# A change to a kernel

A Trainium2 kernel in raw Bass. Each change is traced through the code before it is run; then its result is given, and at the end why.

## The inputs

From the reference program:

~~~python
D_MODEL = 2048
BATCH = 1
SEQ = 256
DEPTH = 2
EXPAND = 2
W_MIX = EXPAND * D_MODEL
W_CONV = W_MIX // 2
CONV_GROUPS = 16
CONV_WIDTH = 3
N_RET_HEADS = 8
W_RET = W_MIX - W_CONV
RET_DV = W_RET // N_RET_HEADS
RET_DK = RET_DV // 2
W_QK = N_RET_HEADS * RET_DK
RET_CHUNK = 128
ROPE_THETA = 10000.0
NORM_EPS = 1e-6
W_IN_SPLITS = (W_CONV, W_CONV, W_CONV, W_CONV, W_QK, W_QK, W_RET, W_RET)
W_IN_TOTAL = sum(W_IN_SPLITS)
kernel_name = "hybrid_shortconv_retention_parallel_heads"
_drawn_inputs = setup_inputs
def setup_inputs(seed: int = 0) -> dict:
    key = jax.random.key(seed)
    ks = jax.random.split(key, 12)
    f32 = jnp.float32
    x = jax.random.normal(ks[0], (BATCH, SEQ, D_MODEL), f32)
    c = jax.random.normal(ks[1], (BATCH, D_MODEL), f32)
    offset = jax.random.randint(ks[2], (BATCH, 1), 0, 1024, dtype=jnp.int32)
    positions = jnp.arange(SEQ, dtype=jnp.int32)[None, :] + offset
    norm_pre = 1.0 + 0.05 * jax.random.normal(ks[3], (DEPTH, D_MODEL), f32)
    norm_post = 1.0 + 0.05 * jax.random.normal(ks[4], (DEPTH, D_MODEL), f32)
    w_ada = 0.1 * D_MODEL ** -0.5 * jax.random.normal(ks[5], (DEPTH, D_MODEL, 3 * D_MODEL), f32)
    b_ada = 0.01 * jax.random.normal(ks[6], (DEPTH, 3 * D_MODEL), f32)
    w_in = D_MODEL ** -0.5 * jax.random.normal(ks[7], (DEPTH, D_MODEL, W_IN_TOTAL), f32)
    conv_w = CONV_WIDTH ** -0.5 * jax.random.normal(ks[8], (DEPTH, CONV_WIDTH, W_CONV), f32)
    gn_gain = 1.0 + 0.05 * jax.random.normal(ks[9], (DEPTH, W_RET), f32)
    w_out = W_MIX ** -0.5 * jax.random.normal(ks[10], (DEPTH, W_MIX, D_MODEL), f32)
    return {"x": x, "c": c, "positions": positions, "norm_pre": norm_pre, "norm_post": norm_post,
            "w_ada": w_ada, "b_ada": b_ada, "w_in": w_in, "conv_w": conv_w,
            "gn_gain": gn_gain, "w_out": w_out}
def setup_inputs(seed=0):
    import zlib
    import numpy as np
    out = dict(_drawn_inputs(seed))
    spreads = {}
    factors = {'norm_pre': 6.423, 'norm_post': 8.0, 'b_ada': 3.971, 'gn_gain': 200.0}
    for name, (base, spread) in spreads.items():
        noise = np.random.default_rng([zlib.crc32(name.encode()), seed]).standard_normal(out[name].shape)
        drawn = base * np.exp(spread * noise) if base else spread * noise
        out[name] = __import__('jax').numpy.asarray(drawn.astype(out[name].dtype))
    for name, factor in factors.items():
        out[name] = (out[name] * factor).astype(out[name].dtype)
    return out
~~~

## The kernel

This version passes the check below. Parts that the changes do not touch are left out, as marked.

~~~python
import math
from contextlib import ExitStack
import numpy as np
import concourse.bass as bass
from concourse import mybir
F32 = mybir.dt.float32
F32R = mybir.dt.float32r
I32 = mybir.dt.int32
ALU = mybir.AluOpType
ACT = mybir.ActivationFunctionType
P = 128
D = 2048
S = 256
LAYERS = 2
KT = D // P
NT = S // P
W_CONV = 2048
HEADS = 8
DK, DV = 128, 256
W_QK = HEADS * DK
CONV_K = 3
EPS = 1e-6
COL_GB, COL_GC, COL_U, COL_G = 0, W_CONV, 2 * W_CONV, 3 * W_CONV
COL_Q = 4 * W_CONV
COL_V = COL_Q + 2 * W_QK
COL_GR = COL_V + HEADS * DV
BLK = 512
TILES = BLK // P
CK = 4
GROUPS = KT // CK
SLOTS = 4
QK, VV, GC, UU, GB, GG, GR = range(7)
BLOCKS = 7
TURNS = 4
CH_TURN = BLOCKS * GROUPS
CH_OUT = (2 * D // (CK * P)) * (D // BLK)
OUT_CH = 2 * D // (CK * P)
CH_LAYER = TURNS * CH_TURN + CH_OUT
POOL_G = 3
SQUARE_ORDER = (0, 1, 3, 2)
LEAD = 4
COL = 32
ADA_START = 8
ADA_TURN = (3, 1)
Z_TURN = 26
Z_OUT = D // P
Z_LAYER = TURNS * Z_TURN + Z_OUT
LO_TURN = 24
LO_LAYER = TURNS * LO_TURN + Z_OUT
PRM_B, PRM_PRE, PRM_POST, PRM_GN, PRM_C, PRM_CW = 0, 96, 128, 160, 192, 208
PRM = 304
def ada_before(layer):
    n = ADA_TURN[layer] * GROUPS
    at = [0] * (CH_TURN + LEAD)
    for i in range(n):
        at[LEAD + 1 + (i * (CH_TURN - LEAD)) // n] += 1
    return at
def mod_points(layer):
    return (GC, GB, GR) if layer == 0 else (GR,)
def build(nc, x, c, positions, norm_pre, norm_post, w_ada, b_ada, w_in, conv_w, gn_gain, w_out,
          consts, decay, out):
    ctx = ExitStack()
    with ctx:
        def sb(name, shape, dt=F32):
            return ctx.enter_context(nc.sbuf_tensor(name, shape, dt))
        def sem(name):
            return ctx.enter_context(nc.semaphore(name))
        xT = sb("xT", [P, KT, S])
        H = sb("H", [P, KT, 2 * S], F32R)
# ... lines 70 to 105 left out
        Z = [ctx.enter_context(nc.psum_tensor(f"Z{t}", [P, 2 * S], F32)) for t in range(4)]
        SC = [ctx.enter_context(nc.psum_tensor(f"SC{t}", [P, 2 * S], F32)) for t in range(2)]
        IN = [ctx.enter_context(nc.psum_tensor(f"IN{t}", [P, 2 * S], F32)) for t in range(2)]
# ... lines 109 to 142 left out
        s_mm = sem("ada_summed")
        s_mod = sem("mod_done")
        s_o = sem("o_squared")
        s_gp = sem("gate_gain_done")
# ... lines 147 to 178 left out
        def hold(eng, name):
            eng.sem_inc(s_held[name], 1)
        class Steps:
            def __init__(self, eng, s):
                self.eng, self.s, self.n, self.turn, self.per = eng, s, 0, None, 0
            def then(self, ins):
                ins.then_inc(self.s, 1)
                self.n += 1
                self.last = self.n if self.turn is None else self.n + self.turn * self.per
            def wait(self):
                self.eng.wait_ge(self.s, self.last)
            def loop(self, turn, per):
                self.turn, self.per, self.at = turn, per, self.n
            def end(self, turns):
                assert self.n - self.at == self.per, (self.n - self.at, self.per)
                self.n += self.per * (turns - 1)
                self.turn = None
        def stage_pos(layer, j, w):
            base = ADA_START * GROUPS
            for earlier in range(layer):
                base += TURNS * (CH_TURN + ADA_TURN[earlier] * GROUPS) + CH_OUT
            return base + w + sum(ada_before(layer)[:w + 1]) + j * (CH_TURN + ADA_TURN[layer] * GROUPS)
        def start_pos(w):
            return GROUPS * (ADA_START - LEAD + 1) + w * (GROUPS + 1)
        def start_ada_pos(k, kc):
            return GROUPS * k + kc + max(0, k - (ADA_START - LEAD))
        def out_pos(layer, nb, w):
            return stage_pos(layer, TURNS, 0) + OUT_CH * nb + w
        def ck(layer, j, w):
            return CH_LAYER * layer + w + j * CH_TURN
        def ck_out(layer, nb, w):
            return CH_LAYER * layer + TURNS * CH_TURN + w + nb * OUT_CH
        def z_at(layer, j, b):
            return 4 + Z_LAYER * layer + 4 * b - (2 if b > VV else 0) + j * Z_TURN
        def zlo_at(layer, j, b):
            return LO_LAYER * layer + 4 * b - (4 if b > VV else 0) + j * LO_TURN
        def z_out(layer, nb):
            return 4 + Z_LAYER * layer + TURNS * Z_TURN + nb * 4
        def zlo_out(layer, nb):
            return LO_LAYER * layer + TURNS * LO_TURN + nb * 4
        def ada_no(layer, j, m):
            return ADA_START + (TURNS * ADA_TURN[0] if layer else 0) + m + j * ADA_TURN[layer]
        def row_bank(k):
            return Z[2 + k] if k < 2 else (IN[0], SC[1])[k % 2]
        def ada_bank(b):
            return SC[1] if b == GC else IN[1]
        def out_banks(g):
            return (Z[0:2], Z[2:4], SC, Z[0:2])[g]
        ADA_WHAT = (((0, 2), (1, 1), (1, 0)), ((1, 2),))
        @block.sync
        def _(sp):
            def load(slot, pos, dst, src, first=False):
                if not first:
                    sp.wait_ge(s_used, pos - SLOTS + 1)
                    hold(sp, "sp")
                sp.dma_start(dst, src).then_inc(s_stage[slot], 16)
            def rows(w, kc):
                return w[kc * CK * P:(kc + 1) * CK * P, :].rearrange("(a p) n -> p a n", p=P)
# ... lines 237 to 248 left out
            def load_qk(l, j, kc, slot):
                dst, src = stage[:, slot, :, :], rows(w_in[l, :, :], kc)
                sp.dma_start(dst[:, :, 0:2 * DK], src[:, :, bass.ds(j * 2 * DK + COL_Q, 2 * DK)])\
                    .then_inc(s_stage[slot], 16)
                sp.dma_start(dst[:, :, 2 * DK:], src[:, :, bass.ds(j * 2 * DK + COL_Q + W_QK, 2 * DK)])\
                    .then_inc(s_k[kc], 16)
            pos = 0
            for k in range(ADA_START):
                g, part = k // 2, 1 - k % 2
                for kc in range(GROUPS + (1 if k >= ADA_START - LEAD else 0)):
                    first_w = k - (ADA_START - LEAD)
                    if pos >= SLOTS:
                        if pos - SLOTS in [start_pos(w) for w in range(LEAD)]:
                            sp.wait_ge(s_used, GROUPS * ADA_START + first_w)
                        else:
                            old = pos - SLOTS - sum(start_pos(w) < pos - SLOTS for w in range(LEAD))
                            sp.wait_ge(s_adapart, old + 1)
                    if kc == GROUPS:
# ... lines 267 to 276 left out
                    pos += 1
            sp.wait_ge(s_adapart, GROUPS * ADA_START)
            sp.dma_start(dec[:, :, :], decay[0, :, :, :]).then_inc(s_dec, 16)
            def turn(l, j, first=0):
                before = ada_before(l)
                ada = 0
                for w in range(first, CH_TURN):
                    for i in range(before[w]):
                        al, part = ADA_WHAT[l][ada // GROUPS]
                        rel = stage_pos(l, 0, w) - before[w] + i
                        p = stage_pos(l, j, w) - before[w] + i
                        load(rel % SLOTS, p, stage[:, rel % SLOTS, :, :],
                             rows(w_ada[al, :, :], ada % GROUPS)[:, :, bass.ds(j * BLK + part * D, BLK)])
                        ada += 1
                    slot, p = stage_pos(l, 0, w) % SLOTS, stage_pos(l, j, w)
                    b, kc = divmod(w, GROUPS)
                    if b == QK:
                        sp.wait_ge(s_used, p - SLOTS + 1)
                        hold(sp, "sp")
                        load_qk(l, j, kc, slot)
                    else:
                        col = {VV: COL_V, GR: COL_GR, GC: COL_GC, UU: COL_U, GB: COL_GB, GG: COL_G}[b]
                        load(slot, p, stage[:, slot, :, :],
                             rows(w_in[l, :, :], kc)[:, :, bass.ds(j * BLK + col, BLK)])
                    if w == CH_TURN - 4:
                        sp.wait_ge(s_p, 2 * TURNS * l + 2 + 2 * j)
                        hold(sp, "sp")
                        sp.dma_start(dec[:, :, :], decay[bass.ds(j + 1, 1), :, :, :]
                                     .rearrange("o p h s -> p (o h) s")).then_inc(s_dec, 16)
            for l in range(LAYERS):
                if l == 0:
                    turn(0, 0, first=LEAD)
                with sp.Fori(1 if l == 0 else 0, TURNS) as j:
                    turn(l, j)
# ... lines 311 to 323 left out
        def _(act):
            def split(slot, value, w, n, block=GROUPS):
                parity = w % 2
                act.wait_ge(s_stage[slot], value)
                for h in range(2):
                    act.wait_ge(s_pe, 4 * n + (4 if h or w % block == 1 else 2))
                    nc.scalar.copy(w_hi[:, 2 * parity + h, :, :],
                                   stage[:, slot, 2 * h:2 * h + 2, :]).then_inc(s_hi, 1)
            def z_low(pe, t, zlo, z):
                act.wait_ge(s_pe, pe)
                act.wait_ge(s_z, z)
                nc.scalar.copy(lo_sb[:, t % 2, :], Z[t][:, S:2 * S]).then_inc(s_zlo, 1)
            def ada_hi(k):
                act.wait_ge(s_acc, k + 1)
                act.wait_ge(s_mm, k)
                nc.scalar.copy(acc_hi[:, :], acc[:, :]).then_inc(s_ahi, 1)
            def x_squares(base, k):
                for i, g in enumerate(SQUARE_ORDER):
                    if k and g == POOL_G:
                        act.wait_ge(s_xp, k)
                    else:
                        act.wait_ge(s_xn, base + g + 1)
                    if i >= 2:
                        act.wait_ge(s_xsum, KT * k + 4 * (i - 1))
                    nc.scalar.activation((bufA, bufB)[i % 2][:, :, :], xT[:, 4 * g:4 * g + 4, :],
                                         ACT.Square).then_inc(s_xsq, 1)
            def h_hi(l, g):
                for t in range(4):
                    k = 4 * g + t
                    act.wait_ge(s_hf, KT * l + k + 1)
                    nc.scalar.activation(H[:, k, 0:S], (bufA, bufB)[g % 2][:, t, :], ACT.Identity,
                                         bias=mod[:, 48 * l + k:48 * l + k + 1]).then_inc(s_hhi, 1)
            act.dma_start(bufC[:, 0, :].bitcast(I32),
                          positions.rearrange("a s -> (a s)").partition_broadcast(P)).then_inc(s_pos, 16)
            act.wait_ge(s_tpc, 4)
            nc.scalar.activation(c_cols[:, :, 0], prm[:, PRM_C:PRM_C + KT], ACT.Silu).then_inc(s_cs, 1)
            nc.scalar.activation(c_silu[:, :], prm[:, PRM_C:PRM_C + KT], ACT.Silu).then_inc(s_cs, 1)
            for g in range(GROUPS):
                for i in range(2):
                    act.wait_ge(s_tp, 3 + 2 * g + i + 1)
                    nc.scalar.copy(xT[:, 4 * g + 2 * i:4 * g + 2 * i + 2, :],
                                   (SC, IN)[g % 2][i][:, :].rearrange("p (t s) -> p t s", t=2)).then_inc(s_xc, 1)
            act.wait_ge(s_xc, 2 * GROUPS)
            act.sem_inc(s_xn, GROUPS)
            def first_split(l, w):
                p = stage_pos(l, 0, w) if l else start_pos(w)
                act.wait_ge(s_k[w], 16 * ((TURNS + 1) * l + 1))
                split(p % SLOTS, 16 * (p // SLOTS + 1), w, ck(l, 0, w))
            x_squares(0, 0)
            ada_hi(0)
            ada_hi(1)
            h_hi(0, 0)
            act.wait_ge(s_tab, 1)
            nc.scalar.activation(sin_t[:, :], bufC[:, 1, :], ACT.Sin).then_inc(s_sin, 1)
            nc.scalar.activation(cos_t[:, :], bufC[:, 1, :], ACT.Sin, scale=0.5).then_inc(s_sin, 1)
            for k in range(2, ADA_START):
                ada_hi(k)
                if ADA_START - LEAD <= k < ADA_START - 1:
                    first_split(0, k - (ADA_START - LEAD))
                if k % 2:
                    h_hi(0, k // 2)
            for l in range(LAYERS):
                before = ada_before(l)
                span = CH_TURN + ADA_TURN[l] * GROUPS
                if l:
                    for g in range(GROUPS):
                        h_hi(l, g)
                for w in range(LEAD - 1 if l == 0 else 2, LEAD):
                    first_split(l, w)
                with act.Fori(0, TURNS) as j:
                    seen = 0
                    for w in range(LEAD, CH_TURN + LEAD):
                        rel = stage_pos(l, 0, w)
                        if w >= CH_TURN:
                            act.wait_ge(s_k[w - CH_TURN], j * 16 + 16 * ((TURNS + 1) * l + 2))
                        split(rel % SLOTS, j * (16 * span // SLOTS) + 16 * (rel // SLOTS + 1), w, ck(l, j, w))
                        seen += before[w]
                        if before[w] and seen % GROUPS == 0:
                            ada_hi(ada_no(l, j, seen // GROUPS - 1))
                        b = w // GROUPS - 1
                        if (b, w % GROUPS) == (GC, 3):
                            act.wait_ge(s_rs, TURNS * l + 1 + j)
                            for q in range(4):
                                ins = nc.scalar.activation(bufC[:, q, :], IN[q // 2][:, (q % 2) * DV:(q % 2 + 1) * DV],
                                                           ACT.Identity, bias=nb4[:, q:q + 1], scale=rs4[:, q:q + 1])
                            ins.then_inc(s_yn, 1)
                        if (b, w % GROUPS) == (GG, 3):
                            act.wait_ge(s_y, TURNS * l + 1 + j)
                            nc.scalar.copy(Y2[:, bass.ds(j * 4, 4), 0:S], bufC[:, :, :]).then_inc(s_yhi, 1)
                        if w % GROUPS:
                            continue
                        if b == VV:
                            act.wait_ge(s_sc, 2 * TURNS * l + 2 + 2 * j)
                            for i in range(NT):
                                act.wait_ge(s_pe, 8 + 4 * ck(l, j, w - 1) + 2 * i + 2)
                                nc.scalar.copy(v_sb[:, i, :], Z[i][:, :]).then_inc(s_z, 1)
                        else:
                            for t in range(TILES):
                                z_low(8 + 4 * ck(l, j, w - 1) + t + 1, t, zlo_at(l, j, b), z_at(l, j, b) + max(0, t - 1))
                        if b == QK:
                            act.wait_ge(s_z, z_at(l, j, b + 1))
                            nc.scalar.copy(bufB[64:128, :, :], bufA[0:64, :, :]).then_inc(s_swap, 1)
                            nc.scalar.copy(bufB[0:64, :, :], bufA[64:128, :, :]).then_inc(s_swap, 1)
                        if b == GR:
                            act.wait_ge(s_z, z_at(l, j, b + 1))
                            nc.scalar.activation(sg[:, :, :], sg[:, :, :], ACT.Silu).then_inc(s_sgr, 1)
# ... lines 430 to 432 left out
                def out_block(nb, first=False, last=False):
                    for w in range(LEAD if first else 1, OUT_CH + (0 if last else 1)):
                        pos = out_pos(l, 0, w)
                        split(w % SLOTS, nb * (16 * OUT_CH // SLOTS) + 16 * (pos // SLOTS + 1), w,
                              ck_out(l, nb, w), OUT_CH)
                        if first and w < LEAD + GROUPS:
                            if w == LEAD:
                                act.wait_ge(s_pe, 8 + 4 * ck_out(l, 0, 0))
                                act.wait_ge(s_yr, 4 + 4 * TURNS * (l + 1))
                            q = 4 * (w - LEAD)
                            nc.scalar.copy(H[:, q:q + 4, 0:S], yr[:, q:q + 4, :]).then_inc(s_yhi, 1)
                    if not last:
                        out_z(nb, first)
                def out_z(nb, first=False):
                    for t in range(TILES):
                        z_low(8 + 4 * ck_out(l, nb, OUT_CH - 1) + t + 1, t, 0, z_out(l, nb) + max(0, t - 1))
                    if not first:
                        act.wait_ge(s_opre, (D // BLK - 1) * l + nb)
                    for t in range(TILES):
                        act.wait_ge(s_z, z_out(l, nb) + t + 1)
                        nc.scalar.activation(bufA[:, t, :], yr[:, bass.ds(nb * 4 + t, 1), :].rearrange("p o s -> p (o s)"),
                                             ACT.Square).then_inc(s_o, 1)
                    act.wait_ge(s_gp, l + 1)
                    act.wait_ge(s_o, KT * l + nb * 4 + 4)
                    for t in range(TILES):
                        o = yr[:, bass.ds(nb * 4 + t, 1), :].rearrange("p o s -> p (o s)")
                        nc.scalar.activation(o, o, ACT.Copy, scale=gp[:, bass.ds(nb * 4 + t, 1)]).then_inc(s_ou, 1)
# ... lines 460 to 477 left out
        def _(dve):
            me = Steps(dve, s_vd)
            V = nc.vector
            def split(slot, parity, n, rest=None):
                for h in range(2):
                    dve.wait_ge(s_hi, 2 * n + h + 1)
                    ins = V.tensor_tensor(w_lo[:, 2 * parity + h, :, :], stage[:, slot, 2 * h:2 * h + 2, :],
                                          w_hi[:, 2 * parity + h, :, :].bitcast(F32), ALU.subtract)
                    ins.then_inc(s_lo, 1)
                if rest:
                    rest()
                dve.wait_ge(s_lo, 2 * n + 2)
                used(2 if rest else 1)
            def ada_chunk(slot, value, kc, first, part):
                if part[0] == 0:
                    dve.wait_ge(s_stage[slot], value)
                for a in part:
                    k = CK * kc + a
                    w = stage[:, slot, a, :]
                    if first and a == 0:
                        ins = V.tensor_scalar(acc[:, :], w, c_silu[:, k:k + 1], None, ALU.mult)
                    else:
                        me.wait()
# ... lines 501 to 504 left out
            def ada_low(k):
                dve.wait_ge(s_ahi, k + 1)
                V.tensor_tensor(acc_lo[:, :], acc[:, :], acc_hi[:, :].bitcast(F32), ALU.subtract).then_inc(s_alo, 1)
            def used(count=1):
                dve.sem_inc(s_used, count)
            def mods(k, col, bank):
                dve.wait_ge(s_mm, k + 1)
                V.tensor_tensor(mod[:, bass.ds(col, 4)], ada_bank(bank)[:, 0:8:2], prm[:, bass.ds(col, 4)], ALU.add)\
                    .then_inc(s_mod, 1)
            def z_out_of(t, zlo, dst):
                dve.wait_ge(s_zlo, zlo)
                V.tensor_tensor(dst, Z[t][:, 0:S], lo_sb[:, t % 2, :], ALU.add).then_inc(s_z, 1)
            def rstd(k, bank):
# ... lines 518 to 527 left out
                for i in range(NT):
                    ins = V.tensor_scalar(diag[:, i * P:(i + 1) * P], ident[:, 0:P], rs2[:, i:i + 1], None, ALU.mult)
                ins.then_inc(s_diag, 1)
                dve.wait_ge(s_rt, k)
            def spread(bank):
                return bank[:, S:2 * S].rearrange("p (o s) -> p o s", o=1).broadcast_to([P, 4, S])
            def h_scale(l, g):
                gains = ga[:, 4 * g:4 * g + 4]
                me.then(V.scalar_tensor_tensor(gains, mod[:, 48 * l + KT + 4 * g:48 * l + KT + 4 * g + 4],
                                               1.0, prm[:, PRM_PRE + KT * l + 4 * g:PRM_PRE + KT * l + 4 * g + 4],
                                               ALU.add, ALU.mult))
                me.wait()
                for t in range(4):
                    k = 4 * g + t
                    V.scalar_tensor_tensor((bufA, bufB)[g % 2][:, t, :], xT[:, k, :], ga[:, k:k + 1], SC[0][:, S:2 * S],
                                           ALU.mult, ALU.mult).then_inc(s_hf, 1)
            def h_low(l, g):
                for t in range(4):
                    k = 4 * g + t
                    dve.wait_ge(s_hhi, KT * l + k + 1)
                    V.scalar_tensor_tensor(H[:, k, S:2 * S], (bufA, bufB)[g % 2][:, t, :], mod[:, 48 * l + k:48 * l + k + 1],
                                           H[:, k, 0:S].bitcast(F32), ALU.add, ALU.subtract).then_inc(s_h, 1)
            V.memset(ones[:, :], 1.0).then_inc(s_tpc, 1)
            me.then(V.memset(cu[:, :, 0:2], 0.0))
            me.then(V.memset(ones_r[:, :].bitcast(F32), 1.0))
            dve.sem_inc(s_used, ADA_START * GROUPS)
            me.then(V.memset(c_cols[:, :, :], 0.0))
            me.wait()
            dve.sem_inc(s_tpc, 1)
            dve.sem_inc(s_z, 4)
            dve.sem_inc(s_yr, 4)
            for i, (col, n) in enumerate(((PRM_B, 96), (PRM_PRE, 112), (PRM_CW, 96))):
                dve.wait_ge(s_tp, i + 1)
                ins = V.tensor_copy(prm[:, col:col + n], Z[i][:, 0:n])
                if i < 2:
                    ins.then_inc(s_tpc, 1)
                else:
                    ins.then_inc(s_tpc, 1)
            dve.wait_ge(s_cs, 2)
            for k in range(ADA_START):
                g, part = k // 2, 1 - k % 2
                dve.wait_ge(s_adapart, GROUPS * (k + 1))
                V.tensor_copy(acc[:, :], row_bank(k)[:, :]).then_inc(s_acc, 1)
                ada_low(k)
                if ADA_START - LEAD <= k < ADA_START - 1:
                    w = k - (ADA_START - LEAD)
                    split(start_pos(w) % SLOTS, w % 2, ck(0, 0, w))
                mods(k, KT * part + 4 * g, 1)
                if k == 1:
                    dve.wait_ge(s_xsum, KT)
                    rstd(1, SC[0])
                if part == 0:
                    dve.wait_ge(s_mod, k + 1)
                    h_scale(0, g)
                    h_low(0, g)
            for l in range(LAYERS):
                yhi0 = l * (TURNS + GROUPS)
                before = ada_before(l)
                span = CH_TURN + ADA_TURN[l] * GROUPS
                for w in range(LEAD - 1 if l == 0 else 2, LEAD):
                    split((stage_pos(l, 0, w) if l else start_pos(w)) % SLOTS, w % 2, ck(l, 0, w))
                with dve.Fori(0, TURNS) as j:
                    me.loop(j, PER_TURN[l])
                    seen = 0
                    for w in range(LEAD, CH_TURN + LEAD):
                        rest = None
                        if before[w]:
                            rel = stage_pos(l, 0, w) - 1
                            kc = seen % GROUPS
                            ada_chunk(rel % SLOTS, j * (16 * span // SLOTS) + 16 * (rel // SLOTS + 1), kc, kc == 0, range(FRONT))
                            rest = lambda: ada_chunk(rel % SLOTS, 0, kc, kc == 0, range(FRONT, CK))
                            seen += 1
                        split(stage_pos(l, 0, w) % SLOTS, w % 2, ck(l, j, w), rest)
                        if before[w] and seen % GROUPS == 0:
                            dve.sem_inc(s_acc, 1)
                            ada_low(ada_no(l, j, seen // GROUPS - 1))
                        b, late = w // GROUPS - 1, w % GROUPS
                        if late == 0 and b != VV:
                            dst = {QK: bufA, GC: bufB, UU: bufA, GB: bufB, GG: bufA, GR: sg}[b]
                            if b == GB:
                                dve.wait_ge(s_cu, TURNS * l + 1 + j)
                            for t in range(TILES):
                                z_out_of(t, zlo_at(l, j, b) + t + 1, dst[:, t, :])
                        if (b, late) == (VV, 2):
                            for h in range(2):
                                dve.wait_ge(s_sc, 2 * TURNS * l + h + 1 + 2 * j)
                                if h == 0:
# ... lines 615 to 618 left out
                        if (b, late) == (GC, 2):
# ... lines 620 to 627 left out
                            ins.then_inc(s_mv, 1)
                        if (b, late) == (GR, 2):
                            dve.wait_ge(s_yhi, yhi0 + 1 + j)
                            V.tensor_tensor(Y2[:, bass.ds(j * 4, 4), S:2 * S], bufC[:, :, :],
                                            Y2[:, bass.ds(j * 4, 4), 0:S].bitcast(F32), ALU.subtract).then_inc(s_y2, 1)
                        if b == GR and late in (1, 3):
                            if late == 1:
                                dve.wait_ge(s_sgr, TURNS * l + 1 + j)
# ... lines 636 to 642 left out
                        for k in (k for k in range(CONV_K) if CONV_STEPS[k] == (b, late)):
                            if k == 0:
                                dve.wait_ge(s_cu, TURNS * l + 1 + j)
                                dve.wait_ge(s_tr, 2 * TURNS * l + 2 + 2 * j)
                            for t in range(TILES):
                                wk = prm[:, bass.ds(j * 4 + PRM_CW + 48 * l + KT * k + t, 1)]
                                if k == 0:
                                    ins = V.tensor_scalar(bufC[:, t, :], cu[:, t, 0:S], wk, None, ALU.mult)
                                else:
                                    ins = V.scalar_tensor_tensor(bufC[:, t, :], cu[:, t, k:k + S], wk,
# ... lines 653 to 659 left out
                        if (b, late) == (GG, 2):
                            dve.wait_ge(s_sg, TURNS * l + 1 + j)
                            dve.wait_ge(s_cg, TURNS * l + 1 + j)
                            V.tensor_tensor(bufC[:, :, :], bufC[:, :, :], bufA[:, :, :], ALU.mult).then_inc(s_y, 1)
                        if b in mod_points(l) and late == 1:
                            m = mod_points(l).index(b)
                            al, part = ADA_WHAT[l][m]
                            mods(ada_no(l, j, m), j * 4 + 48 * al + KT * part, b)
                    me.end(TURNS)
                def out_block(nb, first=False, last=False):
                    for w in range(LEAD if first else 1, OUT_CH + (0 if last and l == LAYERS - 1 else 1)):
                        split(w % SLOTS, w % 2, ck_out(l, nb, w))
                        if first and w < LEAD + GROUPS:
                            q = 4 * (w - LEAD)
                            dve.wait_ge(s_yhi, yhi0 + TURNS + w - LEAD + 1)
                            V.tensor_tensor(H[:, q:q + 4, S:2 * S], yr[:, q:q + 4, :],
                                            H[:, q:q + 4, 0:S].bitcast(F32), ALU.subtract).then_inc(s_hr, 1)
                    for t in range(TILES):
                        z_out_of(t, zlo_out(l, nb) + t + 1,
                                 yr[:, bass.ds(nb * 4 + t, 1), :].rearrange("p o s -> p (o s)"))
                dve.wait_ge(s_mod, ada_no(l, TURNS, 0))
                V.tensor_tensor(gp[:, :], mod[:, 48 * l + 2 * KT:48 * l + 3 * KT],
                                prm[:, PRM_POST + KT * l:PRM_POST + KT * l + KT], ALU.mult).then_inc(s_gp, 1)
# ... lines 683 to 695 left out
                if l < LAYERS - 1:
                    split(stage_pos(l + 1, 0, 1) % SLOTS, 1, ck(l + 1, 0, 1))
                    dve.wait_ge(s_xsum, KT * (l + 2))
                    rstd(2 * l + 3, SC[0])
# ... lines 700 to 708 left out
        def _(pool):
            me = Steps(pool, s_pd)
            G = nc.gpsimd
            def step(ins):
                me.then(ins)
                me.wait()
            def rstd(k):
                pool.wait_ge(s_var, k)
                G.tensor_tensor(rs2[:, :], var2[:, :], mhalf[:, 0:NT], ALU.pow).then_inc(s_pow, 1)
# ... lines 718 to 721 left out
            step(G.tensor_copy(u, bufC[:, 0, :].bitcast(I32)))
            step(G.tensor_scalar(ang, u, ident[:, P:P + 1], None, ALU.mult))
            turn = 2 * math.pi
            c1 = round(turn * 2 ** 9) / 2 ** 9
# ... lines 726 to 728 left out
            for scale in (2.0 ** 20, 2.0 ** 10, 1.0):
                step(G.tensor_scalar(n, ang, 1.0 / (turn * scale), None, ALU.mult))
                step(G.tensor_scalar(n, n, whole, None, ALU.add))
                step(G.tensor_scalar(n, n, whole, None, ALU.subtract))
                for part in (c1, c2, c3):
                    step(G.tensor_scalar(u, n, part * scale, None, ALU.mult))
                    step(G.tensor_tensor(ang, ang, u, ALU.subtract))
            edge = float(np.nextafter(np.float32(math.pi), np.float32(0)))
            step(G.tensor_scalar(ang, ang, edge, None, ALU.min))
            step(G.tensor_scalar(ang, ang, -edge, None, ALU.max))
            pool.sem_inc(s_tab, 1)
            rstd(1)
            pool.wait_ge(s_sin, 2)
            step(G.tensor_tensor(cos_t[:, :], cos_t[:, :], cos_t[:, :], ALU.mult))
            step(G.tensor_scalar(cos_t[:, :], cos_t[:, :], -2.0, 1.0, ALU.mult, ALU.add))
            step(G.tensor_scalar(sin_t[:, :], sin_t[:, :], ident[:, P + 1:P + 2], None, ALU.mult))
            def all4(t):
                return t[:, :].rearrange("p (o s) -> p o s", o=1).broadcast_to([P, 4, S])
            for l in range(LAYERS):
                with pool.Fori(0, TURNS) as j:
# ... lines 749 to 756 left out
                    hold(pool, "pool")
                    me.then(G.tensor_scalar(rs4[:, :], mv[:, :, 1], EPS, None, ALU.add))
                    me.wait()
                    me.then(G.tensor_tensor(rs4[:, :], rs4[:, :], mhalf[:, :], ALU.pow))
                    me.then(G.tensor_scalar(nb4[:, :], mv[:, :, 0], -1.0, None, ALU.mult))
                    me.wait()
                    G.tensor_tensor(nb4[:, :], nb4[:, :], rs4[:, :], ALU.mult).then_inc(s_rs, 1)
# ... lines 764 to 767 left out
                    me.end(TURNS)
                for nb in range(D // BLK - 1):
                    pool.wait_ge(s_o, KT * l + TILES * (nb + 1))
                    if nb == 0:
                        ins = G.tensor_tensor(bufB[:, 0:2, :], bufA[:, 0:2, :], bufA[:, 2:4, :], ALU.add)
                    else:
                        step(G.tensor_tensor(bufB[:, 2:4, :], bufA[:, 0:2, :], bufA[:, 2:4, :], ALU.add))
                        ins = G.tensor_tensor(bufB[:, 0:2, :], bufB[:, 0:2, :], bufB[:, 2:4, :], ALU.add)
                    ins.then_inc(s_opre, 1)
                    pool.wait_ge(s_opre, (D // BLK - 1) * l + nb + 1)
                rstd(2 * l + 2)
                last = slice(4 * POOL_G, 4 * POOL_G + 4)
                pool.wait_ge(s_ou, KT * (l + 1))
                pool.wait_ge(s_rtsb, l + 1)
                step(G.tensor_tensor(yr[:, last, :], yr[:, last, :],
                                     rt_sb.rearrange("p (o s) -> p o s", o=1).broadcast_to([P, 4, S]), ALU.mult))
                G.tensor_tensor(xT[:, last, :], yr[:, last, :], xT[:, last, :], ALU.add).then_inc(s_xp, 1)
                if l < LAYERS - 1:
                    rstd(2 * l + 3)
        @block.tensor
        def _(pe):
            T = nc.tensor
            I = ident[:, 0:P]
            def order(tiles, last):
                if last:
                    return [(t, a) for t in range(tiles) for a in range(CK)]
                return [(t, 2 * h + a) for h in range(2) for t in range(tiles) for a in range(2)]
            def chunk(parity, n, kc, rhs, z, nk=GROUPS, h=None):
                for t, a in order(TILES, kc == nk - 1):
                    if kc == 0 and a == 0:
                        pe.wait_ge(s_z, z(t))
                    if t == 0 and a % 2 == 0:
                        pe.wait_ge(s_lo, 2 * n + a // 2 + 1)
                        if h is not None:
                            pe.wait_ge(s_h, h + CK * kc + a + 2)
                    wh = w_hi[:, 2 * parity + a // 2, a % 2, t * P:(t + 1) * P]
                    wl = w_lo[:, 2 * parity + a // 2, a % 2, t * P:(t + 1) * P]
                    act = rhs(CK * kc + a)
                    start = kc == 0 and a == 0
                    stop = kc == nk - 1 and a == CK - 1
                    if start:
                        T.matmul(Z[t][:, :], wh, act, start=True, stop=False)
                    ins = T.matmul(Z[t][:, 0:S], wl, act[:, 0:S], start=False, stop=False)
                    if not start:
                        ins = T.matmul(Z[t][:, :], wh, act, start=False, stop=stop)
                    if kc == nk - 1 and a == CK - 1:
                        ins.then_inc(s_pe, 1)
                    elif kc < nk - 1 and a % 2 and t == TILES - 1:
                        ins.then_inc(s_pe, 2)
            def v_chunk(parity, n, kc, z):
                for i, a in order(NT, kc == GROUPS - 1):
                    if kc == 0 and a == 0:
                        pe.wait_ge(s_z, z(i))
                    if i == 0 and a % 2 == 0:
                        pe.wait_ge(s_lo, 2 * n + a // 2 + 1)
                    wh = w_hi[:, 2 * parity + a // 2, a % 2, :]
                    wl = w_lo[:, 2 * parity + a // 2, a % 2, :]
                    hh = H[:, CK * kc + a, i * P:(i + 1) * P]
                    hl = H[:, CK * kc + a, S + i * P:S + (i + 1) * P]
                    T.matmul(Z[i][:, :], hh, wh, start=kc == 0 and a == 0, stop=False)
                    T.matmul(Z[i][:, :], hh, wl, start=False, stop=False)
                    ins = T.matmul(Z[i][:, :], hl, wh, start=False,
                                   stop=kc == GROUPS - 1 and a == CK - 1)
                    if kc == GROUPS - 1 and a == CK - 1:
                        ins.then_inc(s_pe, 2)
                    elif kc < GROUPS - 1 and a % 2 and i == NT - 1:
                        ins.then_inc(s_pe, 2)
            def ada_sum(k, b):
                pe.wait_ge(s_alo, k + 1)
                for t in range(TILES):
                    T.matmul(ada_bank(b)[:, 2 * t:2 * t + 2], acc_hi[:, t * P:(t + 1) * P], ones_r[:, :], start=True, stop=False)
                    ins = T.matmul(ada_bank(b)[:, 2 * t:2 * t + 2], acc_lo[:, t * P:(t + 1) * P], ones_r[:, :], start=False, stop=True)
                ins.then_inc(s_mm, 1)
            def spread(k, banks):
                pe.wait_ge(s_diag, k)
                for bank, done in zip(banks, (s_rt, s_rt2)):
                    T.matmul(bank[:, S:2 * S], ones[:, :], diag, start=True, stop=True).then_inc(done, 1)
            def keep_clock(n):
                for _ in range(n):
                    T.matmul(Z[0][:, 0:P], ones[:, :], ones[:, :], start=True, stop=True)
            def x_sum(k):
                for g in range(GROUPS):
                    pe.wait_ge(s_xsq, GROUPS * k + g + 1)
                    for t in range(4):
                        T.matmul(SC[0][:, 0:S], ones[:, :], (bufA, bufB)[g % 2][:, t, :], start=g == 0 and t == 0,
                                 stop=g == 3 and t == 3).then_inc(s_xsum, 1)
            pe.wait_ge(s_par, 16 * 12)
            for i, n in enumerate((96, 112, 96)):
                T.transpose(Z[i][:, 0:n], bufA[0:n, i, 0:P], ident[0:n, 0:n]).then_inc(s_tp, 1)
            def x_transposes():
                pe.wait_ge(s_x, 32)
                rows = yr[:, :, :].rearrange("p t s -> p (t s)")
                for g in range(GROUPS):
                    if g >= 2:
                        pe.wait_ge(s_xc, 2 * (g - 1))
                    for i in range(2):
                        for q in range(2):
                            for tok in range(NT):
                                col = tok * D + (4 * g + 2 * i + q) * P
                                ins = T.transpose((SC, IN)[g % 2][i][:, q * S + tok * P:q * S + (tok + 1) * P],
                                                  rows[:, col:col + P], I)
                        ins.then_inc(s_tp, 1)
            def turn(l, j, first=0):
                for b in range(BLOCKS):
                    pb = b - 1 if b else GR
                    z0 = z_at(l, j, b) - (2 if pb == VV else 4)
                    for kc in range(first if b == QK else 0, GROUPS):
                        w = GROUPS * b + kc
                        z = lambda t: z0 + min(t + 1, 2 if pb == VV else 4)
                        if b == VV:
                            v_chunk(w % 2, ck(l, j, w), kc, z)
                        else:
                            chunk(w % 2, ck(l, j, w), kc, lambda k: H[:, k, :], z, h=KT * l if b == QK else None)
                    if b == VV:
                        pe.wait_ge(s_rope, TURNS * l + 1 + j)
                        pe.wait_ge(s_yr, 4 * TURNS * l + 4 + 4 * j)
                        for h in range(2):
                            q, k = bufC[:, h, :], bufC[:, 2 + h, :]
                            T.matmul(SC[h][:, 0:S], k[:, 0:P], q, start=True, stop=True)
                            T.matmul(SC[h][:, S:S + P], k[:, P:S], q[:, P:S], start=True, stop=True).then_inc(s_sc, 1)
                    if b == GC:
                        for h in range(2):
                            pe.wait_ge(s_p, 2 * TURNS * l + h + 1 + 2 * j)
                            pe.wait_ge(s_z, z_at(l, j, GC))
                            v0, v1 = (v_sb[:, i, h * DV:(h + 1) * DV] for i in range(NT))
                            T.matmul(IN[h][:, 0:DV], p_sb[:, h, 0:P], v0, start=True, stop=True)
                            T.matmul(IN[h][:, DV:2 * DV], p_sb[:, h, P:2 * P], v0, start=True, stop=False)
                            T.matmul(IN[h][:, DV:2 * DV], p_sb[:, h, 2 * P:3 * P], v1, start=False, stop=True)\
                                .then_inc(s_in, 1)
                    if b == UU:
                        pe.wait_ge(s_yn, TURNS * l + 1 + j)
                        for h in range(2):
                            for e in range(2):
                                for i in range(NT):
                                    ins = T.transpose(SC[h][:, e * S + i * P:e * S + (i + 1) * P],
                                                      bufC[:, 2 * h + i, e * P:(e + 1) * P], I)
                            ins.then_inc(s_tr, 1)
                    if b in mod_points(l):
                        ada_sum(ada_no(l, j, mod_points(l).index(b)), b)
            pe.sem_inc(s_pe, 8)
            pe.wait_ge(s_tpc, 5)
            pe.wait_ge(s_cs, 2)
            for k in range(ADA_START):
                if k >= 2:
                    pe.wait_ge(s_acc, k - 1)
                for kc in range(GROUPS):
                    slot, turns_of_ring = start_ada_pos(k, kc) % SLOTS, start_ada_pos(k, kc) // SLOTS
                    pe.wait_ge(s_stage[slot], 16 * (turns_of_ring + 1))
                    for a in range(CK):
                        ins = T.matmul(row_bank(k)[COL * a:COL * (a + 1), :], c_cols[:, CK * kc + a, :], stage[:, slot, a, :],
                                       start=kc == 0, stop=kc == GROUPS - 1)
                    ins.then_inc(s_adapart, 1)
                    if (k, kc) == (3, 0):
                        spread(1, SC[:1])
                if k == 0:
                    x_transposes()
                if k == 1:
                    x_sum(0)
                if k:
                    if k > 1:
                        pe.wait_ge(s_mod, k - 1)
                    ada_sum(k - 1, GR)
                if ADA_START - LEAD <= k < ADA_START - 1:
                    w = k - (ADA_START - LEAD)
                    chunk(w % 2, ck(0, 0, w), w, lambda k: H[:, k, :], lambda t: t + 1, h=0)
            pe.wait_ge(s_mod, ADA_START - 1)
            ada_sum(ADA_START - 1, GR)
            for l in range(LAYERS):
                if l == 0:
                    turn(0, 0, first=LEAD - 1)
                with nc.Fori(1 if l == 0 else 0, TURNS, engines=(mybir.EngineType.PE,), hint_back_edge=True) as j:
                    turn(l, j)
                def src(k):
                    return Y2[:, k, :] if k < KT else H[:, k - KT, :]
                for nb in range(D // BLK):
                    if nb == 1:
                        pe.wait_ge(s_mod, ada_no(l, TURNS, 0))
                    for w in range(OUT_CH):
                        if nb == 0:
                            if w < GROUPS:
                                pe.wait_ge(s_y2, TURNS * l + w + 1)
                            else:
                                pe.wait_ge(s_hr, GROUPS * l + w - GROUPS + 1)
                        chunk(w % 2, ck_out(l, nb, w), w, src, lambda t: z_out(l, nb) - 4 + t + 1, nk=OUT_CH)
                pe.wait_ge(s_opre, (D // BLK - 1) * (l + 1))
                for t in range(2):
                    T.matmul(IN[0][:, 0:S], ones[:, :], bufB[:, t, :], start=t == 0, stop=False)
                for t in range(TILES):
                    pe.wait_ge(s_o, KT * (l + 1) - TILES + t + 1)
                    ins = T.matmul(IN[0][:, 0:S], ones[:, :], bufA[:, t, :], start=False, stop=t == TILES - 1)
                ins.then_inc(s_osum, 1)
                spread(2 * l + 2, IN)
                if l < LAYERS - 1:
                    keep_clock(10)
                    x_sum(l + 1)
# ... lines 963 to 978 left out
PER_TURN = [ADA_TURN[l] * GROUPS * CK + 4 + (CONV_K - 1) * TILES for l in range(LAYERS)]
FRONT = 3
CONV_STEPS = ((UU, 2), (GB, 0), (GB, 2))
def constants():
# ... lines 983 to 988 left out
    gamma = 1.0 - 2.0 ** (-5.0 - np.arange(HEADS))
    diff = np.arange(S)[None, :] - np.arange(P)[:, None]
    dec = np.where(diff[None] >= 0, gamma[:, None, None] ** np.maximum(diff, 0)[None], 0.0) * DK ** -0.5
    dec = dec.reshape(TURNS, 2, P, S).transpose(0, 2, 1, 3)
    dec = np.concatenate([dec, dec[:1]])
    return cst, np.ascontiguousarray(dec.astype(np.float32))
_INS = ["x", "c", "positions", "norm_pre", "norm_post", "w_ada", "b_ada", "w_in", "conv_w", "gn_gain", "w_out"]
def kernel(**inputs):
# ... lines 997 to 1000 left out
    for name in _INS:
        a = np.ascontiguousarray(inputs[name])
        arrays[f"in_{name}"] = a
        args.append(nc.dram_tensor(f"in_{name}", a.shape, mybir.dt.from_np(a.dtype), kind="ExternalInput").ap())
    for name, a in zip(("consts", "decay"), constants()):
        arrays[name] = a
        args.append(nc.dram_tensor(name, a.shape, F32, kind="ExternalInput").ap())
    args.append(nc.dram_tensor("out", (1, S, D), F32, kind="ExternalOutput").ap())
# ... lines 1009 to 1012 left out
~~~

## The check

Each version is built for the chip and then run in the instruction-level simulator with its race detector on. The run must end, and the outputs must be finite and agree with the reference within bounds. A version can fail by a data race, a semaphore race, a deadlock, NaN or inf, wrong values, a read of memory that it has not written, or a refusal by the build. The simulator fills memory that was never written with NaN and refuses most reads of bytes that still belong to an earlier tile.

## Change 1, to the kernel above

~~~diff
--- before.py
+++ after.py
@@ -38,6 +38,10 @@
 CH_LAYER = TURNS * CH_TURN + CH_OUT
 POOL_G = 3
 SQUARE_ORDER = (0, 1, 3, 2)
+FIRST_AT = (((5, 0), (5, 1), (5, 2), (5, 3)),
+            ((6, 0), (6, 1), (6, 2), (6, 3)),
+            ((7, 0), (8, 0), (8, 0), (8, 1)))
+SUM_AT = 1
 LEAD = 4
 COL = 32
 ADA_START = 8
@@ -378,7 +382,7 @@
             nc.scalar.activation(cos_t[:, :], bufC[:, 1, :], ACT.Sin, scale=0.5).then_inc(s_sin, 1)
             for k in range(2, ADA_START):
                 ada_hi(k)
-                if ADA_START - LEAD <= k < ADA_START - 1:
+                if ADA_START - LEAD <= k:
                     first_split(0, k - (ADA_START - LEAD))
                 if k % 2:
                     h_hi(0, k // 2)
@@ -388,7 +392,7 @@
                 if l:
                     for g in range(GROUPS):
                         h_hi(l, g)
-                for w in range(LEAD - 1 if l == 0 else 2, LEAD):
+                for w in range(LEAD if l == 0 else 2, LEAD):
                     first_split(l, w)
                 with act.Fori(0, TURNS) as j:
                     seen = 0
@@ -569,7 +573,7 @@
                 dve.wait_ge(s_adapart, GROUPS * (k + 1))
                 V.tensor_copy(acc[:, :], row_bank(k)[:, :]).then_inc(s_acc, 1)
                 ada_low(k)
-                if ADA_START - LEAD <= k < ADA_START - 1:
+                if ADA_START - LEAD <= k:
                     w = k - (ADA_START - LEAD)
                     split(start_pos(w) % SLOTS, w % 2, ck(0, 0, w))
                 mods(k, KT * part + 4 * g, 1)
@@ -584,7 +588,7 @@
                 yhi0 = l * (TURNS + GROUPS)
                 before = ada_before(l)
                 span = CH_TURN + ADA_TURN[l] * GROUPS
-                for w in range(LEAD - 1 if l == 0 else 2, LEAD):
+                for w in range(LEAD if l == 0 else 2, LEAD):
                     split((stage_pos(l, 0, w) if l else start_pos(w)) % SLOTS, w % 2, ck(l, 0, w))
                 with dve.Fori(0, TURNS) as j:
                     me.loop(j, PER_TURN[l])
@@ -792,8 +796,11 @@
                 if last:
                     return [(t, a) for t in range(tiles) for a in range(CK)]
                 return [(t, 2 * h + a) for h in range(2) for t in range(tiles) for a in range(2)]
-            def chunk(parity, n, kc, rhs, z, nk=GROUPS, h=None):
-                for t, a in order(TILES, kc == nk - 1):
+            def chunk(parity, n, kc, rhs, z, nk=GROUPS, h=None, quarter=None):
+                steps = order(TILES, kc == nk - 1)
+                if quarter is not None:
+                    steps = steps[4 * quarter:4 * quarter + 4]
+                for t, a in steps:
                     if kc == 0 and a == 0:
                         pe.wait_ge(s_z, z(t))
                     if t == 0 and a % 2 == 0:
@@ -907,6 +914,11 @@
             pe.sem_inc(s_pe, 8)
             pe.wait_ge(s_tpc, 5)
             pe.wait_ge(s_cs, 2)
+            def first_quarters(at):
+                for w in range(LEAD - 1):
+                    for quarter in range(4):
+                        if FIRST_AT[w][quarter] == at:
+                            chunk(w % 2, ck(0, 0, w), w, lambda k: H[:, k, :], lambda t: t + 1, h=0, quarter=quarter)
             for k in range(ADA_START):
                 if k >= 2:
                     pe.wait_ge(s_acc, k - 1)
@@ -919,19 +931,19 @@
                     ins.then_inc(s_adapart, 1)
                     if (k, kc) == (3, 0):
                         spread(1, SC[:1])
+                    if k > 1 and kc == SUM_AT:
+                        pe.wait_ge(s_mod, k - 1)
+                        ada_sum(k - 1, GR)
+                    first_quarters((k, kc))
                 if k == 0:
                     x_transposes()
                 if k == 1:
                     x_sum(0)
-                if k:
-                    if k > 1:
-                        pe.wait_ge(s_mod, k - 1)
-                    ada_sum(k - 1, GR)
-                if ADA_START - LEAD <= k < ADA_START - 1:
-                    w = k - (ADA_START - LEAD)
-                    chunk(w % 2, ck(0, 0, w), w, lambda k: H[:, k, :], lambda t: t + 1, h=0)
+                    ada_sum(0, GR)
+            first_quarters((ADA_START, 0))
             pe.wait_ge(s_mod, ADA_START - 1)
             ada_sum(ADA_START - 1, GR)
+            first_quarters((ADA_START, 1))
             for l in range(LAYERS):
                 if l == 0:
                     turn(0, 0, first=LEAD - 1)
~~~

### Trace

1. The hunks in order.
 - New names `FIRST_AT`, a 3×4 table of (k, kc), and `SUM_AT = 1`.
 - ACT: `first_split` now also runs at k = 7 (w = 3). It touches `w_hi`, `stage`, `s_hi`.
 - ACT preamble: for l = 0 the range becomes `range(4, 4)`, which is empty.
 - DVE start loop: `split` also at k = 7. It touches `w_lo`, `s_lo`, `s_used`.
 - DVE preamble: empty for l = 0.
 - PE `chunk`: new `quarter` slices the 16 steps by four.
 - PE: new `first_quarters`.
 - PE start loop: `ada_sum(k - 1, GR)` for k > 1 moves from the end of row k to after kc = 1. Chunks 0 to 2 are dealt out in quarters. Banks IN[1] and Z, semaphores `s_mm`, `s_pe`.

2. Does slicing keep each chunk whole? For kc = w < 3 the order is h, t, a. Quarter 0 is h=0, t=0,1; quarter 1 is h=0, t=2,3; quarters 2 and 3 repeat this for h=1. The `s_lo` and `s_h` waits sit at t == 0, so in quarters 0 and 2. `ins.then_inc(s_pe, 2)` needs a odd and t == 3, so it falls in quarters 1 and 3. The table gives chunk 0 (5,0..3), chunk 1 (6,0..3), chunk 2 (7,0), (8,0), (8,0), (8,1). The calls after the loop cover (8,0) and (8,1), and the inner loop emits quarter 1 before quarter 2. Each quarter is emitted once and in order, and `s_pe` runs 8, 10, 12, 14, 16, 18, 20 as before.

3. Can interleaving break accumulation in PSUM? Z[t] is started at h=0, a=0 of chunk 0 and must stay open until chunk 3. Between quarters PE writes row matmuls to `row_bank(k)`, which for k ≥ 2 is IN[0] or SC[1], and `ada_sum` to IN[1]. The Trainium skill confines a `first_mm` clear to the 2 KiB bank of the output, so no Z bits are cleared. `row_bank` used Z[2] and Z[3] for k = 0, 1, but PE has passed `s_acc` ≥ 4 before row 5, so DVE has copied those out. `z(t) = t + 1` is met by `dve.sem_inc(s_z, 4)`; the parameter copies out of Z[0..2] precede `s_tpc` = 5.

4. The moved `ada_sum`. At (k,1) PE waits `s_mod` ≥ k-1, then `s_alo` ≥ k.
 - k = 2: `s_mod` 1 comes from mods(0), which needs `s_mm` 1 from `ada_sum(0)` at k = 1, still after `x_sum(0)`. `s_alo` 2 needs row 1, complete, and `ada_hi(1)`, whose `s_mm` 1 is met.
 - k = 3: spread at (3,0) waits `s_diag`. DVE reaches `rstd` after mods(1), `s_mm` 2, now from (2,1). DVE then leaves `rstd` on `s_rt`, does h_scale and h_low for group 0, and reaches `ada_low(2)`, for which row 2 is complete. ACT reaches `ada_hi(2)` after h_hi(0,0) and `s_tab`, neither needing (3,1) or later; the printed Pool code sets `s_tab` before its `rstd(1)` without waiting on later PE work.
 - General k: `ada_low(k-1)` follows DVE's mods(k-2), needing `s_mm` k-1 from (k-1,1).
 No cycle appears.

5. Are accumulators or banks overwritten early by the earlier sum? `ada_sum(k-1)` overwrites IN[1] only after mods(k-2) has read it, by `s_mod` ≥ k-1. `ada_hi(k)` overwrites `acc_hi` after `s_mm` ≥ k. `ada_low(k)` overwrites `acc_lo` after `s_ahi` k+1, which implies the same. DVE's row copy out of IN[0] or SC[1] touches a bank PE returns to only at row k+2, after `s_acc` ≥ k+1. IN[1] was last read by ACT for x group 3; `x_sum` waits for squares, which follow `s_xc` 8 through `s_xn`. Closed.

6. Chunk 0 at (5,0): `s_lo` ≥ 1, `s_h` ≥ 2. DVE split(0) is in iteration 4, before mods(4). ACT's `ada_hi(4)` needs `s_mm` 4, from (4,1), and `first_split(0)` needs `s_pe` 2 and 4, already 8. The load is position 20, slot 0, with `s_adapart` ≥ 17. `s_h` 4 is h_low(0,0), DVE iteration 1. Good.

7. Ring positions. Position 24, the load for (5,3), waits `s_used` ≥ 33, given by split(0), which needs no later PE work. Position 25 (w = 1) waits `s_adapart` 21, from (5,0), incremented before that point's quarter. Split(1) in DVE iteration 5 needs row 5 complete and `s_mm` 5 from (5,1), so chunk 1 at (6,0) has `s_lo` 3. `s_h` 6 and 8 come from group 1 in iteration 3. ACT's `h_hi(0, 2)` blocks until mods(5), fed at (6,1), but it stands after `first_split(1)`. Position 29 for (6,3) waits `s_used` 34, after split(1). Position 30 (w = 2) waits `s_adapart` 25, from (6,0).

8. Chunk 2 at (7,0). Split(2) on ACT waits `s_pe` 10 and 12, chunk 0 complete at (5,3). It follows `h_hi(0, 2)`, released after (6,1). DVE split(2) precedes mods(6). `s_h` 10 and 12 are group 2, DVE iteration 5, fed by (6,1). Position 34 for (7,3) waits `s_used` 35 from split(2). No cycle.

9. The new split(3). Does it overwrite parity 1 while chunk 1 reads it? ACT waits `4 * 3 + 2` = 14 and then 16. Chunk 1 ends with `s_pe` = 16 at (6,3), and 14 marks its first half. The increments sit on matmuls, which the Trainium skill says complete in program order. DVE writes the matching `w_lo` half only after `s_hi` 7 and 8. The source is position 35, slot 3: ninth load, `16 * (35 // 4 + 1)` = 144, gated by `s_adapart` 29. It is loaded without needing split(3).

10. Does split(3) before mods(7) block the finish? PE at (8,0) needs `s_lo` 6 and `s_h` 12, both supplied earlier. Then `s_mod` 7 is mods(6), fed at (7,1). `ada_sum(7)` needs `ada_low(7)`, which stands before split(3). Mods(7), h_scale and h_hi group 3 follow. Then `turn(0, 0, first=3)` takes chunk 3 with `s_lo` 7 and 8.

11. Counts into the loop. `s_used` is 36 after split(3), as with the removed preamble call; position 39 waits 36. ACT's loop at w = 4 waits `s_pe` 18 then 20, from chunk 2 at (8,0) and (8,1). Layer 1 ranges keep 2 and 3. The moved `split` calls never touch `me`, so `PER_TURN` holds.

12. Lines 267 to 276, `rstd` and part of `ada_chunk` are left out; none is altered. Weighing it: no cycle, early overwrite or miscounted increment was found. The riskiest new access is ACT's early write of `w_hi` parity 1 for w = 3, closed by `act.wait_ge(s_pe, 4 * n + (4 if h or w % block == 1 else 2))` against chunk 1's end at 16. The forecast is that the version passes.

Verdict before the run: it passes the check (chance of passing: 93 in 100).

### Result

The version passed the check.

## Why change 1 passed

A near version deadlocked:

~~~text
DeadlockException: Deadlock detected!
simulate(): machine quiescent with 53 timeline(s) still parked — deadlock:
  core 0 I-1196: parked on SemWait { wait: SyncWait { sync_type: semaphore, id: 152, ant_name: Some("x_summed"), wait_mode: sem_ge_imm, wait_value: Some(4), wait_reg: None }, receive_overhead_ns: 8 }
  core 0 I-3256: parked on SemWait { wait: SyncWait { sync_type: semaphore, id: 138, ant_name: Some("ada_hi_done"), wait_mode: sem_ge_imm, wait_value: Some(1), wait_reg: None }, receive_overhead_ns: 7 }
[cut]
~~~

From that version to this one:

~~~diff
--- before.py
+++ after.py
@@ -932,7 +932,6 @@
                     if (k, kc) == (3, 0):
                         spread(1, SC[:1])
-                    if k and kc == SUM_AT:
-                        if k > 1:
-                            pe.wait_ge(s_mod, k - 1)
+                    if k > 1 and kc == SUM_AT:
+                        pe.wait_ge(s_mod, k - 1)
                         ada_sum(k - 1, GR)
                     first_quarters((k, kc))
@@ -941,4 +940,5 @@
                 if k == 1:
                     x_sum(0)
+                    ada_sum(0, GR)
             first_quarters((ADA_START, 0))
             pe.wait_ge(s_mod, ADA_START - 1)
~~~

The easiest place to break was row 1 on PE, where `ada_sum(0, GR)` must stay behind `x_sum(0)`. `ada_sum(0, GR)` waits `s_alo` 1; `ada_low(0)` on DVE waits `s_ahi` 1; ACT issues `ada_hi(0)` only after `x_squares(0, 0)`. The third square there waits `s_xsum` 4, which `x_sum(0)` supplies with its first four matmuls.

The near version ran `if k and kc == SUM_AT:`, so at (1, 1) PE entered `ada_sum(0, GR)` ahead of `x_sum(0)`. That closes a cycle of PE, DVE and ACT. Its message fits: the wait on `x_summed` 4 is ACT's third square, and the wait on `ada_hi_done` 1 is likely DVE's `ada_low(0)`. PE's own wait is not among the two entries printed before the cut.

In the passing version `if k > 1 and kc == SUM_AT:` skips row 1, and the `if k == 1:` block runs `x_sum(0)` and then `ada_sum(0, GR)`. From row 2 on, the early sum depends only on PE work already issued, such as rows, sums, `spread(1, SC[:1])` at (3, 0) and earlier quarters. The deciding rule comes from the code: each queue runs past a wait only when it is met. The message confirms it.

On a chip. No chip run of this version is shown, and a pass in the simulator leaves that open.

The trace in hindsight. The forecast was right. Step 4 decided it, with "still after `x_sum(0)`" and the wait chain for general k. It kept the right order in view but never followed ACT from `ada_hi(0)` back to the `s_xsum` 4 wait, so the cycle that this order prevents went unnamed, and step 12 ranked the `w_hi` write for w = 3 as riskier. The pass settles the doubts about the quarters, the ring waits and the early `w_hi` write in the simulator only. Steps 4 and 6 to 9 lean in part on left-out lines of `rstd` and of the start loads, as step 12 partly says.

To carry over. When a wait-bearing step moves earlier on one queue, follow its producer back through the other engines' program order, first trip included, and check that none of them is waiting for work now issued behind the moved step.
